# A change to a kernel

A Trainium2 kernel in raw Bass. Each change is traced through the code before it is run; then its result is given, and at the end why.

## The inputs

From the reference program:

~~~python
D_MODEL = 1024
BATCH = 1
SEQ = 256
DEPTH = 4
CHUNK = 64
QBLOCK = 128
ROPE_THETA = 10000.0
EPS = 1e-6
N_MIXERS = 3
N_A = (DEPTH + 2) // 3
N_B = (DEPTH + 1) // 3
N_C = DEPTH // 3
A_WIDTH = D_MODEL
CONV_WIDTH = 3
B_HEADS = 16
B_HEAD_DIM = 64
B_WIDTH = B_HEADS * B_HEAD_DIM
IDX_HEADS = 8
IDX_DIM = 64
IDX_ROPE_DIM = 32
TOPK_MAX = 256
B_IN_COLS = 4 * B_WIDTH + IDX_HEADS * IDX_DIM + IDX_DIM + IDX_HEADS
C_HEADS = 16
C_Q_LORA = 384
C_KV_LORA = 256
C_NOPE = 64
C_ROPE = 32
C_V = 64
C_QK = C_NOPE + C_ROPE
C_WIDTH = C_HEADS * C_V
C_IN_COLS = C_Q_LORA + C_KV_LORA + C_ROPE + C_WIDTH
DEPTH_2 = 2
N_MIXERS_2 = 2
EXPAND = 2
D_INNER = EXPAND * D_MODEL
POOL_WINDOWS = (2, 4, 8, 16)
N_POOL_GROUPS = len(POOL_WINDOWS)
POOL_GROUP_DIM = D_INNER // N_POOL_GROUPS
SB_HEADS = 16
SB_QK_DIM = 64
SB_V_DIM = D_INNER // SB_HEADS
SB_QK_WIDTH = SB_HEADS * SB_QK_DIM
Q_BLOCK = 128
RMS_EPS = 1e-6
N_POOL_LAYERS = (DEPTH_2 + 1) // 2
N_SB_LAYERS = DEPTH_2 // 2
def setup_inputs(seed=0):
    out = dict(first_inputs(seed))
    for name, value in second_inputs(seed + 1).items():
        if name != "x":
            out[name + "_2"] = value
    return out
def setup_inputs(seed=0):
    import zlib
    import numpy as np
    out = dict(_drawn_inputs(seed))
    spreads = {}
    factors = {'b_norm': 2.781,
     'b_q_norm': 8.0,
     'b_k_norm': 8.0,
     'c_norm': 8.0,
     'c_q_lat_norm': 8.0,
     'c_kv_lat_norm': 8.0,
     'c_q_norm': 8.0,
     'c_k_norm': 8.0,
     'norm_g_2': 4.042,
     'pool_scale_2': 7.192,
     'norm_f_2': 2.712}
    for name, (base, spread) in spreads.items():
        noise = np.random.default_rng([zlib.crc32(name.encode()), seed]).standard_normal(out[name].shape)
        drawn = base * np.exp(spread * noise) if base else spread * noise
        out[name] = __import__('jax').numpy.asarray(drawn.astype(out[name].dtype))
    for name, factor in factors.items():
        out[name] = (out[name] * factor).astype(out[name].dtype)
    return out
~~~

## The kernel

This version passes the check below. Parts that the changes do not touch are left out, as marked.

~~~python
from contextlib import ExitStack
import numpy as np
import concourse.bass as bass
from concourse import mybir
F32 = mybir.dt.float32
F32R = mybir.dt.float32r
I32 = mybir.dt.int32
ACT = mybir.ActivationFunctionType
ALU = mybir.AluOpType
ds = bass.ds
P = 128
D = 1024
T = 256
NK = D // P
# ... lines 15 to 26 left out
A0, B0, C0, A1, P0, S0, END = 0, 10, 22, 32, 42, 58, 74
G_A, G_CW, G_CB, G_B, G_C, G_N2, G_NF = 0, 16, 64, 80, 88, 96, 112
G_QL, G_KVL, G_BQ, G_BK, G_CQ, G_CK, G_PS = 120, 123, 125, 126, 127, 128, 129
G_COLS = 145
# ... lines 31 to 48 left out
        self.eng, self.sem, self.n, self.reg, self.per = eng, sem, 0, None, 0
# ... lines 50 to 59 left out
def build(nc, a, out):
    ctx = ExitStack()
    with ctx:
        base = [16512]
        def at(name, shape, dt, offset):
            return nc.alloc_sbuf_tensor_at(name, shape, dt, offset=offset)
        def put(name, shape, dt=F32):
            n = int(np.prod(shape[1:])) * 4
            offset = base[0]
            base[0] = (offset + n + 31) // 32 * 32
            return at(name, shape, dt, offset)
        raw = [put(f"raw{i}", [P, SLOT]) for i in range(2)]
        whi = [put(f"whi{i}", [P, SLOT], F32R) for i in range(2)]
        wlo = [put(f"wlo{i}", [P, SLOT], F32R) for i in range(2)]
# ... lines 74 to 79 stand in the diff
        sqy = at("sqy", [P, 2 * NK, T], F32, yh_at)
        arena_at = base[0]
        arena = put("arena", [P, 48, T])
        tile_bytes = 4 * T
        y2h = at("y2h", [P, NK, T], F32R, arena_at)
        y2l = at("y2l", [P, NK, T], F32R, arena_at + 8 * tile_bytes)
        ySh = at("ySh", [P, NK, T], F32R, arena_at + 32 * tile_bytes)
        ySl = [at(f"ySl{i}", [P, 4, T], F32R, arena_at + 8 * i * tile_bytes) for i in range(2)]
# ... lines 88 to 93 stand in the diff
        grow = at("grow", [P, 2, P], F32, arena_at + 22 * tile_bytes)
        vB = at("vB", [P, NT, 1024], F32, arena_at + 16 * tile_bytes)
        vC = at("vC", [P, NT, 1024], F32, arena_at + 32 * tile_bytes)
        vS = at("vS", [P, NT, 2048], F32, arena_at + 16 * tile_bytes)
        score = at("score", [P, W384], F32, arena_at + 37 * tile_bytes)
        relu = [at(f"relu{i}", [P, W384], F32, arena_at + 37 * tile_bytes + 4 * W384 * (i + 1)) for i in range(2)]
        kis = at("kis", [P, NT, P], F32, arena_at + 42 * tile_bytes)
        kif = at("kif", [72, T], F32, arena_at + 44 * tile_bytes)
        ki_b = at("ki_b", [P, NT, 32], F32, arena_at + 43 * tile_bytes)
        ang = at("ang", [P, 3, NT, 48], F32, arena_at + 28 * tile_bytes)
        trig = at("trig", [P, 2, NT, 48], F32, arena_at + 31 * tile_bytes)
        gain_b = at("gain_b", [P, 4, 64], F32, arena_at + 9 * tile_bytes)
        gain_c = at("gain_c", [P, 4, 32], F32, arena_at + 8 * tile_bytes)
        lat = at("lat", [P, NT, 640], F32, arena_at + 8 * tile_bytes)
        lat_scrap = at("lat_scrap", [P, 2, 4, W384], F32, arena_at + 13 * tile_bytes)
        kfull = [at(f"kfull{i}", [P, 8, 96], F32, arena_at + 3 * i * tile_bytes) for i in range(4)]
        qk_tab = at("qk_tab", [P, 2, 2, NT, 64], F32, arena_at + 28 * tile_bytes)
        idx_tab = at("idx_tab", [P, 2, NT, 32], F32, arena_at + 30 * tile_bytes)
        pos_i = at("pos_i", [P, NT], I32, arena_at + 30 * tile_bytes)
        pos_f = at("pos_f", [P, NT], F32, arena_at + 30 * tile_bytes + 64)
        yrow = at("yrow", [P, NT, D], F32, arena_at + 16 * tile_bytes)
        gain_f = at("gain_f", [P, D], F32, xh_at)
        final_scrap = at("final_scrap", [P, 2, D], F32, arena_at + 40 * tile_bytes)
        count = at("count", [P, 4 * T], F32, arena_at + 43 * tile_bytes)
        cst = put("cst", [P, C_COLS])
        ident, ones, tri = (cst[:, c:c + P] for c in (C_ID, C_ONE, C_TRI))
        G = put("G", [P, G_COLS])
        c_tab = put("c_tab", [P, 2, 2, NT, 32])
        hf = put("hf", [P, 3, 2, NT * HEADS])
        nf = put("nf", [P, NT * HEADS])
        mask = put("mask", [P, W384])
        pick = put("pick", [P, W384])
        r = put("r", [P, T])
        r2 = put("r2", [P, T])
        rT = put("rT", [P, 8])
        wi = put("wi", [P, NT, 8])
        top8 = put("top8", [P, 8])
        stat = put("stat", [P, 4, 4])
        work_at = base[0]
        work = put("work", [P, 6, W384])
        qraw = [at("qraw0", [P, 8, 96], F32, work_at), at("qraw1", [P, 8, 96], F32, work_at + 8 * W384),
                at("qraw2", [P, 8, 96], F32, yh_at + 5 * tile_bytes), at("qraw3", [P, 8, 96], F32, yh_at + 13 * tile_bytes)]
        qturn, qturn_v = put("qturn", [P, 8, 32]), at("qturn_v", [P, 8, 32], F32, arena_at + 44 * tile_bytes)
        krs, krt = put("krs", [P, NT, 32]), put("krt", [P, NT, 32])
        lss, lms, lfac, lscr = put("lss", [P, 8]), put("lms", [P, 4]), put("lfac", [P, 4]), put("lscr", [P, 4])
        rr, krc = put("rr", [P, NT]), put("krc", [P, NT])
# ... lines 140 to 145 stand in the diff
        def sem(name):
            if name not in sems:
                sems[name] = ctx.enter_context(nc.semaphore(name))
            return sems[name]
        landed = [sem("landed0"), sem("landed1")]
        hi_ready, lo_ready = sem("hi_ready"), sem("lo_ready")
        unit_done = sem("unit_done")
        block = ctx.enter_context(nc.Block())
        def acc_tile(s, n):
            return acc[:, 2 * s + n // 2, (n % 2) * T:(n % 2) * T + T]
        def raw_slot(j):
            n = 2 * (j % 4)
# ... lines 158 to 166 left out
        def over_heads(ap):
            return ap.rearrange("p (h d) -> p h d", h=1).broadcast_to([P, 8, ap.shape[1]])
# ... lines 169 to 173 left out
        def c_bank(e):
            return (acc[:, 0, :], acc[:, 1, :], aux[:, 2, :], aux[:, 3, :])[e % 4]
        def kv_signal(e):
            return ("kv_psum", e + 1) if e < 7 else ("unit_done", C0 + 4)
        def q_signal(e):
            return (("q_psum", 1), ("q_psum", 2), ("q_psum", 3), ("unit_done", C0 + 5),
                    ("q_psum", 4), ("unit_done", C0 + 6), ("q_psum", 5), ("unit_done", C0 + 7))[e]
        def k_square(e):
            return arena[:, 44 + e % 4, :]
        def turn_bank(i):
            if i < 12:
                return (aux[:, 0, :], aux[:, 1, :], acc[:, 2, :], acc[:, 3, :])[i % 4]
            return acc[:, 1 - i % 2, :]
# ... lines 187 to 190 left out
        def turn_out(i):
            t = 16 + 2 * i if i < 8 else 2 * (i - 8)
            return arena[0:96, t:t + 2, :], (G_CK if i < 8 else G_CQ)
        def heads96(bank):
            return bank[0:96, :].rearrange("p (n t) -> p n t", n=2)
        TOKEN_UNITS = (B0, B0 + 2, B0 + 3, B0 + 4, B0 + 5)
        TOKEN_TILES = (32, 0, 8, 4, 12)
        def turned_bank(j):
            return aux[:, 2 + j % 2, :]
        def logit_buf(h):
            return work[:, (0, 1, 4, 5)[h % 4], :], stat[:, h % 4, :]
        def stick_bank(half, t):
            return aux[:, t, :] if half else acc[:, 2 + t, :]
        HALVES = (slice(0, 512), slice(512, 1024))
        def aux_tile(n):
            return aux[:, n // 2, (n % 2) * T:(n % 2) * T + T]
        shapes = {B0 + 1: (8, 72), C0: (8, 336), C0 + 1: (8, 336), C0 + 3: (2, 2048), C0 + 4: (3, 768),
                  C0 + 5: (3, 384), C0 + 6: (3, 384)}
# ... lines 209 to 214 stand in the diff
        for first in (A0 + 8, B0 + 10, C0 + 8, A1 + 8):
            shapes[first] = shapes[first + 1] = (4, 1024)
        for first in (P0 + 12, S0 + 12):
            for u in range(first, first + 4):
                shapes[u] = (4, 1024)
        def unit_shape(u):
            return shapes.get(u, (8, 512))
        def half_cut(u):
            k, c = unit_shape(u)
            return (k + 1) // 2 * c, k * c
        def quarters(u, halves):
# ... lines 226 to 230 left out
        FILLERS = (("v", 1), ("z", 1), ("z", 2), ("v", 2), ("z", 3), ("v", 3))
        FILL = [(f, 4 * half, 4) for f in range(6) for half in range(2)]
        FILLED = (2, 4, 6, 8, 10, 12)
        def free_slot(eng, u):
            eng.wait_ge(lo_ready, 2 * u - 2)
        @block.sync
        def _(sp):
            def load(u, pieces):
                if u >= 2:
                    free_slot(sp, u)
                for dst, src in pieces:
                    sp.dma_start(dst, src).then_inc(landed[u % 2], 16)
# ... lines 243 to 246 left out
            def plain(u, w, k0, c0):
                k, c = unit_shape(u)
# ... lines 249 to 254 left out
            def conv_layer(u0, j):
# ... lines 256 to 260 left out
                def whole(dst, f, signal):
                    to = dst[:, :].rearrange("p (k c) -> p k c", k=8)
                    for s in range(4):
                        sp.dma_start(to[:, :, s * P:s * P + P], src[s][:, :, f * P:f * P + P]).then_inc(signal, 16)
                def step(b, f, guard):
                    dst = slot(b, 8, 512)
                    if guard is not None:
                        sp.wait_ge(lo_ready, guard)
# ... lines 269 to 322 left out
            sp.wait_ge(unit_done, S0 + 12)
# ... lines 324 to 330 left out
        def _(act):
            me = Chain(act, sem("act_chain"))
            A = nc.scalar.activation
            def small_inputs(first):
# ... lines 335 to 345 left out
                for dst, src in others:
                    act.dma_start(dst, src).then_inc(sem("grow_in"), 16)
# ... lines 348 to 354 left out
            def first_quarter(u, q):
                c = slice(1024 * q, 1024 * q + 1024)
                act.wait_ge(sem(f"first_in{q}" if u == 0 else f"second_in{q}"), 32)
                A(whi[u][:, c], raw[u][:, c], ACT.Copy).then_inc(sem("first_hi") if q % 2 == 0 else hi_ready, 1)
            def split_half(b, lo, hi, third=False):
                A(whi[b][:, lo:hi], (raw_third if third else raw[b])[:, lo:hi], ACT.Copy).then_inc(hi_ready, 1)
            def split_quarter(u, q):
                if q == 0:
                    act.wait_ge(landed[u % 2], 64 * (u // 2))
                    act.wait_ge(unit_done, u - 1)
# ... lines 365 to 370 left out
            def split(u, part=(0, 1)):
                cut, end = half_cut(u)
                if 0 in part:
                    act.wait_ge(landed[u % 2], 64 * (u // 2))
                    if u >= 2:
                        act.wait_ge(unit_done, u - 1)
# ... lines 377 to 398 left out
            def y_high(count, dst, src):
                act.wait_ge(sem("y_ready"), count)
                A(dst, src, ACT.Copy).then_inc(sem("yh_ready"), 1)
            y_count = [0]
            def conv_layer(u0, m):
                cgS, zr, sz, yA = (arena[:, n, :] for n in (10, 12, 14, 17))
                def step(b, i, j, u):
                    act.wait_ge(unit_done, u + 1)
                    A(cgS, acc_tile(b, 1), ACT.Copy).then_inc(sem("cg_ready"), 1)
# ... lines 408 to 413 left out
                    act.wait_ge(sem("y_ready"), y0 + j + 1)
                    A(yh[:, ds(j, 1), :], yA, ACT.Copy).then_inc(sem("yh_ready"), 1)
# ... lines 416 to 436 left out
            def first_half(u):
                act.wait_ge(landed[u % 2], 64 * (u // 2))
                act.wait_ge(unit_done, u - 1)
                for q in range(2):
                    c = slice(1024 * q, 1024 * q + 1024)
                    A(whi[u % 2][:, c], raw[u % 2][:, c], ACT.Copy).then_inc(hi_ready if q else sem("quarter_hi"), 1)
            act.wait_ge(unit_done, B0 + 1)
            for t in range(NT):
                A(raw_slot(t), acc[:, t, :], ACT.Copy).then_inc(sem("tok_raw"), 1)
            first_half(B0 + 2)
            root(1, log=True)
            def token_raw(e):
                act.wait_ge(unit_done, TOKEN_UNITS[e] + 1)
# ... lines 450 to 472 left out
            act.wait_ge(unit_done, B0 + 2)
            A(kif[:, :], acc[0:72, 2, 0:T], ACT.Copy).then_inc(sem("ki_flat"), 1)
# ... lines 475 to 482 left out
            A(arena[:, 36, :], aux[:, 0, 0:T], ACT.Copy).then_inc(sem("ki_out"), 1)
            token_out(0)
            token_raw(1)
            for h in range(8):
# ... lines 487 to 489 left out
                A(relu[h % 2][:, :], aux[:, h % 2, 0:W384], ACT.Relu).then_inc(sem("idx_relu"), 1)
# ... lines 491 to 514 left out
            def values(v, u, n, s):
                act.wait_ge(unit_done, u + 1)
# ... lines 517 to 522 left out
            def silu(t, n, count):
                act.wait_ge(sem("z_raw"), count)
                A(arena[:, t:t + n, :], arena[:, t:t + n, :], ACT.Silu).then_inc(sem("z_ready"), 1)
            tanhs = [0]
            def half_tanh(t, count):
                act.wait_ge(sem("z_raw"), count)
# ... lines 529 to 531 left out
                A(tz[:, :, :], arena[:, t:t + 2, :], ACT.Tanh).then_inc(sem("tanh_ready"), 1)
# ... lines 533 to 576 left out
            def turn_copy(i):
                act.wait_ge(sem("head_turned"), i + 1)
                dst, gain = turn_out(i)
                A(dst, heads96(turn_bank(i)), ACT.Copy, scale=G[0:96, gain:gain + 1]).then_inc(sem("turn_out_a"), 1)
            def log_root(src, dst, wait, count, signal):
                act.wait_ge(sem(wait), count)
                me.link(A(dst, src, ACT.Ln))
                A(dst, dst, ACT.Exp, scale=-0.5).then_inc(sem(signal), 1)
# ... lines 585 to 593 left out
            act.wait_ge(unit_done, C0 + 2)
# ... lines 595 to 602 left out
            A(lat[:, 0, 0:336], acc[:, 2, 0:336], ACT.Copy, scale=lfac[:, 2:3]).then_inc(sem("lat_a"), 1)
# ... lines 604 to 610 left out
            for c in range(4):
# ... lines 612 to 615 left out
                A(kfull[2 * (c // 2)][:, h:h + 4, 0:64], src[:, :, 0:64], ACT.Copy).then_inc(sem("k_raw_a"), 1)
# ... lines 617 to 628 left out
            for c in range(4):
# ... lines 630 to 633 left out
                A(qraw[2 * g][:, h:h + 4, :], src, ACT.Copy).then_inc(sem("q_out_a"), 1)
# ... lines 635 to 657 left out
            softmax_heads(1)
            split(A1)
            renorm(3, G_A + 8)
            split(A1 + 1)
            root(3)
            conv_layer(A1, 3)
            nc.scalar.preload_act_table_set("natural_log_exp_and_others")
            renorm(4, G_N2)
            split(P0 + 1, (0,))
            root(4, log=True)
            split(P0 + 1, (1,))
            def pooled_high(g):
# ... lines 670 to 675 stand in the diff
                    split(P0 + i + 2)
                    if g < 3:
                        pooled_high(g)
                    act.wait_ge(sem("z_raw"), 4 + g + 1)
                    A(arena[:, 39:43, :], arena[:, 39:43, :], ACT.Silu).then_inc(sem("z_ready"), 1)
                else:
                    y_count[0] += 1
                    dst = (yh if g < 2 else y2h)[:, 4 * (g % 2):4 * (g % 2) + 4, :]
                    split(P0 + i + 2, (0, 1) if g == 2 else (0,))
                    if g == 2:
                        pooled_high(3)
                    y_high(y_count[0], dst, arena[:, 39:43, :])
                    if g != 2:
                        split(P0 + i + 2, (1,))
            split(P0 + 14)
            split(P0 + 15)
# ... lines 692 to 703 left out
            for i in range(HEADS + 1):
                if i in FILLED:
                    kind, n = FILLERS[FILLED.index(i)]
                    if kind == "v":
# ... lines 708 to 755 left out
        def _(dve):
            me = Chain(dve, sem("dve_chain"))
            V = nc.vector
            TT, TS, STT = V.tensor_tensor, V.tensor_scalar, V.scalar_tensor_tensor
            def split_half(b, lo, hi, third=False):
                TT(wlo[b][:, lo:hi], (raw_third if third else raw[b])[:, lo:hi], whi[b][:, lo:hi].bitcast(F32),
                   ALU.subtract).then_inc(lo_ready, 1)
            def first_quarter(u, q):
# ... lines 764 to 768 left out
                TT(wlo[u][:, c], raw[u][:, c], whi[u][:, c].bitcast(F32), ALU.subtract)\
                    .then_inc(sem("first_lo") if q % 2 == 0 else lo_ready, 1)
            def split_quarter(u, q):
# ... lines 772 to 778 left out
                if q % 2:
                    ins.then_inc(lo_ready, 1)
# ... lines 781 to 790 left out
            def renorm(m, gain):
                for c in range(5):
                    if c < 4:
# ... lines 794 to 797 left out
                        elif m:
                            dve.wait_ge(unit_done, (A0, B0, C0, A1, P0, S0, END)[m])
                        dst = xT[:, 2 * c:2 * c + 2, :]
                        src = (acc[:, 2 + c, :] if c < 2 else aux[:, c - 2, :]) if m in (2, 3) else aux[:, c, :]
                        src = src.rearrange("p (n t) -> p n t", n=2)
                        if m == 0:
                            V.tensor_copy(dst, src).then_inc(sem("x_ready"), 1)
                        else:
                            TT(dst, src, dst, ALU.add).then_inc(sem("x_ready"), 1)
                    if c and gain is not None:
                        dve.wait_ge(sem("x_ready"), 4 * m + c)
                        for n in (2 * c - 2, 2 * c - 1):
                            dve.wait_ge(sem("xh_ready"), 8 * m + n + 1)
                            STT(xl[:, n, :], xT[:, n, :], G[:, gain + n:gain + n + 1], xh[:, n, :].bitcast(F32),
# ... lines 812 to 814 left out
            def token_squares(m):
                dve.wait_ge(sem("sq_ready"), 2 * m + 2)
                me.link(TT(arena[:, 0:4, :], arena[:, 0:4, :], arena[:, 4:8, :], ALU.add))
                me.link(TT(arena[:, 0:2, :], arena[:, 0:2, :], arena[:, 2:4, :], ALU.add))
                TT(arena[:, 0, :], arena[:, 0, :], arena[:, 1, :], ALU.add).then_inc(sem("sq_sum"), 1)
            def newton(x, ms, t):
                me.link(TT(t, x, x, ALU.mult))
                me.link(STT(t, t, -0.5, ms, ALU.mult, ALU.mult))
                return STT(x, t, 1.5, x, ALU.add, ALU.mult)
            def factor(m, square=False, spread=True, log=False):
                dve.wait_ge(sem("ssq_done"), m + 1)
                TS(rT[:, 0:2], aux[:, 0, 0:2], 1.0 / D, EPS, ALU.mult, ALU.add).then_inc(sem("ms_ready"), 1)
                dve.wait_ge(sem("ms_ready"), m + 1)
                dve.wait_ge(sem("sd_ready"), m + 1)
                if not log:
                    me.link(V.reciprocal(rT[:, 4:6], rT[:, 2:4]))
# ... lines 831 to 839 stand in the diff
                return ap.rearrange("p (n t) -> p n t", n=2)
            rb = r[:, :].rearrange("p (n t) -> p n t", n=1).broadcast_to([P, 2, T])
            def take(u, t, name, scale=None, s=None, space=acc):
                dve.wait_ge(unit_done, u + 1)
                for c in range(2):
                    src, dst = two(space[:, 2 * (u % 2 if s is None else s) + c, :]), arena[:, t + 2 * c:t + 2 * c + 2, :]
                    if scale is None:
                        ins = TT(dst, src, rb, ALU.mult)
                    else:
                        ins = STT(dst, src, scale, rb, ALU.mult, ALU.mult)
                ins.then_inc(sem(name), 1)
            V.memset(pick[:, 0:P], 1.0).then_inc(sem("warm_ready"), 1)
            dve.wait_ge(sem("ga_psum"), 1)
            me.link(V.tensor_copy(G[:, 0:16], acc[:, 3, 0:16]))
# ... lines 854 to 858 left out
            V.tensor_copy(G[:, 16:G_COLS], aux[:, 2, 16:G_COLS]).then_inc(sem("g_ready"), 1)
            dve.wait_ge(sem("g_ready"), 1)
            factor(0, square=True)
            def conv_layer(u0, j2, k):
                cgS, u0t, zr, bgr, sz, c1, g, yA = (arena[:, n, :] for n in (10, 11, 12, 13, 14, 15, 16, 17))
                w0 = G_CW + 24 * j2
                def col(n, j):
                    return G[:, ds(j + n, 1)]
                def step(b, j, u):
                    dve.wait_ge(unit_done, u + 1)
                    TT(zr, acc_tile(b, 3), r[:, :], ALU.mult).then_inc(sem("zr_ready"), 1)
                    dve.wait_ge(sem("cg_ready"), j + (8 * k + 1))
                    TT(u0t, cgS, acc_tile(b, 2), ALU.mult).then_inc(sem("u0_ready"), 1)
                    TT(bgr, acc_tile(b, 0), r[:, :], ALU.mult).then_inc(sem("acc_free"), 1)
# ... lines 873 to 876 left out
                    me.link(TS(c1, upad[:, 2:T + 2], col(w0 + 16, j), col(G_CB + 8 * j2, j), ALU.mult, ALU.add))
                    me.link(STT(c1, upad[:, 1:T + 1], col(w0 + 8, j), c1, ALU.mult, ALU.add))
                    me.link(STT(c1, upad[:, 0:T], col(w0, j), c1, ALU.mult, ALU.add))
# ... lines 880 to 882 left out
                    TT(yA, c1, g, ALU.mult).then_inc(sem("y_ready"), 1)
# ... lines 884 to 894 left out
            def mean_square(m):
                dve.wait_ge(sem("ssq_done"), m + 1)
                TS(rT[:, 0:2], aux[:, 0, 0:2], 1.0 / D, EPS, ALU.mult, ALU.add).then_inc(sem("ms_ready"), 1)
            def first_half(u):
                for q in range(2):
# ... lines 900 to 904 left out
                    TT(wlo[u % 2][:, c], raw[u % 2][:, c], whi[u % 2][:, c].bitcast(F32), ALU.subtract)\
                        .then_inc(lo_ready if q else sem("quarter_lo"), 1)
# ... lines 907 to 934 left out
            def half_mean(g):
                dve.wait_ge(sem("square_used"), 4 * g + 4)
                TS(half_heads(0, g), half_heads(0, g), 1 / 64, EPS, ALU.mult, ALU.add).then_inc(sem("hmB_ready"), 1)
# ... lines 938 to 1028 left out
            def gate(t, z0, o, n, gates):
# ... lines 1030 to 1032 left out
                TT(ytmp[:, :], o, arena[:, z0 + t, :], ALU.mult).then_inc(sem("y_ready"), 1)
# ... lines 1034 to 1083 left out
            def turn_copy(i):
                dve.wait_ge(sem("head_turned"), i + 1)
                dst, gain = turn_out(i)
                TS(dst, heads96(turn_bank(i)), G[0:96, gain:gain + 1], None, ALU.mult).then_inc(sem("turn_out_v"), 1)
# ... lines 1088 to 1102 left out
            TS(lms[:, :], lms[:, :], EPS, None, ALU.add).then_inc(sem("lat_ms"), 1)
# ... lines 1104 to 1113 left out
            TS(lat[:, 1, 0:336], acc[:, 3, 0:336], lfac[:, 3:4], None, ALU.mult).then_inc(sem("lat_v"), 1)
# ... lines 1115 to 1135 left out
            for c in range(4):
# ... lines 1137 to 1151 left out
                if c % 2:
                    g = c // 2
                    dve.wait_ge(sem("k_summed"), 4 * g + 4)
                    for t in range(NT):
                        ins = TS(c_heads(0, 1, g)[:, t, :], c_heads(0, 1, g)[:, t, :], 1 / 96, krc[:, t:t + 1],
                                 ALU.mult, ALU.add)
                    ins.then_inc(sem("k_ms"), 1)
            split(C0 + 5)
            for c in range(4):
# ... lines 1161 to 1168 left out
                for t in range(NT):
                    dve.wait_ge(sem("q_squared"), 2 * c + t + 1)
                    V.tensor_reduce(hf[:, 0, 0, HEADS * t + 4 * c:HEADS * t + 4 * c + 4],
                                    work[:, 4 + t, :].rearrange("p (h d) -> p h d", d=96), mybir.AxisListType.X, ALU.add)\
                        .then_inc(sem("q_summed"), 1)
                if c % 2:
                    dve.wait_ge(sem("q_summed"), 4 * g + 4)
                    TS(c_heads(0, 0, g), c_heads(0, 0, g), 1 / 96, EPS, ALU.mult, ALU.add).then_inc(sem("q_ms"), 1)
# ... lines 1177 to 1190 left out
            TT(q, q, qturn_v[:, :, :], ALU.add).then_inc(sem("q_done_v"), 1)
            split_quarter(C0 + 7, 0)
            q_factor(0)
            split_quarter(C0 + 7, 1)
            softmax_heads(1, mask, 40)
            split(A1)
            renorm(3, G_A + 8)
            split(A1 + 1)
            factor(3, square=True)
            conv_layer(A1, 1, 1)
            gate_n[0] = 32
            split(A1 + 10)
            renorm(4, G_N2)
            token_squares(4)
# ... lines 1205 to 1212 stand in the diff
                hi, lo = (yh, yl) if g < 2 else (y2h, y2l)
                TT(lo[:, rows, :], arena[:, 39:43, :], hi[:, rows, :].bitcast(F32), ALU.subtract)\
                    .then_inc(sem("yl_ready"), 1)
            for i, (kind, g) in enumerate(POOL_UNITS):
                dve.wait_ge(unit_done, P0 + i + 1)
                psum = [two(acc[:, 2 * (i % 2) + c, :]) for c in range(2)]
# ... lines 1219 to 1242 stand in the diff
            pool_y_low(3)
            split(P0 + 14)
            split(P0 + 15)
            split(S0)
            renorm(5, G_N2 + 8)
            split(S0 + 1)
            factor(5)
            take(S0, 0, "sb_raw", 0.125)
            split(S0 + 2)
            take(S0 + 1, 8, "sb_raw")
            split(S0 + 3)
# ... lines 1254 to 1257 left out
            take(S0 + 4, 32, "z_raw")
            split(S0 + 6)
            dve.wait_ge(sem("stick_in"), 16)
            for i in range(HEADS + 3):
                if 1 <= i <= HEADS:
# ... lines 1263 to 1265 left out
                    STT(l, work[:, h % 2, :], 0.0, l, ALU.max, ALU.add).then_inc(sem("sp_ready"), 1)
                if i in FILLED:
                    kind, n = FILLERS[FILLED.index(i)]
                    if kind == "z":
                        take(S0 + 6 + FILLED.index(i), 32 + 4 * n, "z_raw", s=1)
                if i < HEADS:
# ... lines 1272 to 1274 left out
                    TT(work[:, i % 2, :], aux[:, i % 2, 0:W384], mask[:, :], ALU.add).then_inc(sem("zs_ready"), 1)
# ... lines 1276 to 1279 left out
                if 1 <= i <= HEADS:
                    h = i - 1
                    dve.wait_ge(sem("c_psum"), h + 1)
                    TT(work[:, h % 2, :], work[:, h % 2, :], aux[:, 2 + h % 2, 0:W384], ALU.subtract)\
                        .then_inc(sem("expo_ready"), 1)
                if i >= 3:
# ... lines 1286 to 1289 left out
                    TT(ytmp[:, :], acc[:, h % 2, 0:T], arena[:, 32 + h, :], ALU.mult).then_inc(sem("y_ready"), 1)
# ... lines 1291 to 1299 left out
            for t in range(NT):
# ... lines 1301 to 1305 left out
                STT(ms, lss[:, 2 * t + 1:2 * t + 2], 1.0 / D, part, ALU.mult, ALU.add).then_inc(sem("ms_ready"), 1)
# ... lines 1307 to 1314 left out
        def _(pool):
            TT, TS = nc.gpsimd.tensor_tensor, nc.gpsimd.tensor_scalar
# ... lines 1317 to 1321 left out
            for n, name in enumerate(("b_q_norm", "b_k_norm")):
                pool.dma_start(gain_b[:, n, :], a[name].broadcast_to([P, 64])).then_inc(sem("gain_in"), 16)
            for n, name in enumerate(("c_q_norm", "c_k_norm")):
                pool.dma_start(gain_c[:, n, :], a[name][:, 64:96].broadcast_to([P, 32])).then_inc(sem("gain_in"), 16)
            pool.dma_start(mask[:, :], a["chunk_mask"]).then_inc(sem("mask_in"), 16)
            yl_n = [0]
            def y_low(dst, src, high):
                yl_n[0] += 1
                pool.wait_ge(sem("yh_ready"), yl_n[0])
                TT(dst, src, high.bitcast(F32), ALU.subtract).then_inc(sem("yl_ready"), 1)
            def conv_layer(k):
                cgS, u0t, zr, bgr, sz, c1, g, yA = (arena[:, n, :] for n in (10, 11, 12, 13, 14, 15, 16, 17))
                if k == 1:
                    pool.wait_ge(sem("x_ready"), 13)
                    pool.dma_start(count[:, :], a["counts"].broadcast_to([P, 4 * T])).then_inc(sem("count_in"), 16)
# ... lines 1337 to 1366 left out
            def token_squares(m):
# ... lines 1368 to 1370 left out
                TT(arena[:, 0, :], arena[:, 0, :], arena[:, 1, :], ALU.add).then_inc(sem("sq_sum"), 1)
# ... lines 1372 to 1423 left out
            def y_parts(hi, lo):
                pool.wait_ge(sem("y_ready"), yl_n[0] + 1)
# ... lines 1426 to 1447 left out
            for g in range(2):
                for t in range(NT - g):
# ... lines 1450 to 1455 left out
                    TT(q, q, qturn[:, :, :], ALU.add).then_inc(sem("q_done"), 1)
# ... lines 1457 to 1465 left out
            mid = slice(16, 16 + T)
            pool.wait_ge(sem("pad_clear"), 1)
            for g in range(4):
                pool.wait_ge(sem("xb_taken"), 2 * g + 2)
                src = 0
                for n in range(ORDER[g] + 1):
                    w, lo = 2 ** n, 2 ** (n + 1) - 1
                    dst = 1 + n % 2
# ... lines 1474 to 1479 left out
                TT(pad[2][:, :, mid], pad[src][:, :, mid], pad[0][:, :, mid], ALU.subtract).then_inc(sem("pooled"), 1)
                pool.wait_ge(sem("ph_ready"), g + 1)
                TT(pl[:, :, :], pad[2][:, :, mid], ph[:, :, :].bitcast(F32), ALU.subtract).then_inc(sem("pl_ready"), 1)
# ... lines 1483 to 1491 left out
        def _(pe):
            def mm(out_, lhsT, rhs, start, stop=False):
                return nc.tensor.matmul(out_, lhsT, rhs, start=start, stop=stop, skip_group_check=True)
# ... lines 1495 to 1498 left out
            def w_view(u, k, c):
                return (whi[u % 2][:, 0:k * c].rearrange("p (k c) -> p k c", k=k),
                        wlo[u % 2][:, 0:k * c].rearrange("p (k c) -> p k c", k=k))
            def unit(u, tiles, h, l, before=None, k0=0, first=True, part=None):
                K, C = unit_shape(u)
                wh, wl = w_view(u, K, C)
                ka, kn = part or (0, K)
                for k in range(ka, ka + kn):
                    if u < 2 and k % 4 == 0:
                        pe.wait_ge(sem("first_lo"), 2 * u + k // 4 + 1)
                    if u < 2 and k % 4 == 2:
                        pe.wait_ge(lo_ready, 2 * u + k // 4 + 1)
                    if u == C0 + 7 and k in (0, 2):
                        pe.wait_ge(lo_ready if k else sem("quarter_lo"), 2 * u + 1 if k else 2)
                    elif u >= 2 and k == 0:
                        pe.wait_ge(lo_ready, 2 * u + 1)
                    if u >= 2 and k == (K + 1) // 2:
                        pe.wait_ge(lo_ready, 2 * u + 2)
                    if before:
                        before(k)
                    for n, (o, c, m) in enumerate(tiles):
                        ins = three(o, wh[:, k, c:c + m], wl[:, k, c:c + m], h[:, k0 + k, :], l[:, k0 + k, :],
                                    first and k == 0 and n % 2 == 0)
                if ka + kn == K:
                    ins.then_inc(unit_done, 1)
            def in_tiles(s):
                return [(acc_tile(s, n), P * n, P) for n in range(4)]
            def x_wait(m):
                def before(k):
                    pe.wait_ge(sem("xl_ready"), 8 * m + k + 1)
                    if k == 6 and m == 0:
                        transpose_parameters()
                        pe.wait_ge(sem("cst_in"), 16)
# ... lines 1532 to 1544 left out
            def spread_late(m):
                def before(k):
                    if k == 1:
                        square_sums(m)
                    if k == (5 if m == 5 else 4):
                        spread(m)
# ... lines 1551 to 1556 left out
            def out_unit(u, k0, h, l, wait, first):
                unit(u, [(aux_tile(n), P * n, P) for n in range(NK)], h, l, wait, k0=k0, first=first)
            def last_out_unit(u, k0, h, l, before):
                wh, wl = w_view(u, 4, 1024)
                pe.wait_ge(lo_ready, 2 * u + 2)
# ... lines 1562 to 1568 left out
                ins.then_inc(unit_done, 1)
# ... lines 1570 to 1588 left out
            def transpose_parameters():
# ... lines 1590 to 1592 left out
                nc.tensor.transpose(aux[:, 2, P:P + 18], grow[0:18, 1, :], ident[0:18, 0:18]).then_inc(sem("g_psum"), 1)
# ... lines 1594 to 1596 left out
            def conv_layer(u0, m, k, y0):
                unit(u0, in_tiles(0), xh, xl, x_wait(m))
                unit(u0 + 1, in_tiles(1), xh, xl, spread_late(m))
                whv, wlv = zip(*(w_view(b, 8, 512) for b in range(2)))
                with pe.Fori(1, 4) as i:
                    for b in range(2):
                        pe.wait_ge(sem("acc_free"), i * 2 + (8 * k + b - 1))
                        for kt in range(8):
                            if kt in (0, 4):
                                pe.wait_ge(lo_ready, i * 4 + (2 * (u0 + b) + 1 + kt // 4))
# ... lines 1607 to 1610 left out
                        ins.then_inc(unit_done, 1)
                out_pair(u0 + 8, y0)
            conv_layer(A0, 0, 0, 0)
            def token_unit(u, before=None, part=(0, 8)):
                k_, c_ = unit_shape(u)
                wh, wl = w_view(u, k_, c_)
                for k in range(part[0], part[0] + part[1]):
                    if u == B0 + 2 and k in (0, 2):
                        pe.wait_ge(lo_ready if k else sem("quarter_lo"), 2 * u + 1 if k else 1)
                    elif k in (0, 4):
                        pe.wait_ge(lo_ready, 2 * u + 1 + k // 4)
# ... lines 1622 to 1627 left out
                if sum(part) == 8:
                    ins.then_inc(unit_done, 1)
# ... lines 1630 to 1638 left out
            def spread_at(m, at):
                def before(k):
                    if k == at:
                        spread(m)
# ... lines 1643 to 1646 left out
            def taken(name, count):
                pe.wait_ge(sem(name), count)
# ... lines 1649 to 1663 left out
            def index_scores(h):
# ... lines 1665 to 1672 left out
                mm(o[:, P:W384], arena[rows, t, P:T], arena[rows, 36, :], True).then_inc(sem("idx_s"), 1)
# ... lines 1674 to 1681 left out
            def turn_at(at):
                def before(k):
                    if k in at:
                        turn_tokens(at[k])
# ... lines 1686 to 1702 left out
            def v_unit(u, s, k0=0, kn=8):
                wh, wl = w_view(u, 8, 512)
                for k in range(k0, k0 + kn):
                    if k in (0, 4):
                        pe.wait_ge(lo_ready, 2 * u + 1 + k // 4)
# ... lines 1708 to 1711 left out
                if k0 + kn == 8:
                    ins.then_inc(unit_done, 1)
# ... lines 1714 to 1733 left out
            def attention_out(u, y0, k, half):
                wh, wl = w_view(u, 4, 1024)
                if k % 2 == 0:
                    pe.wait_ge(lo_ready, 2 * u + 1 + k // 2)
# ... lines 1738 to 1742 left out
                if k == 3 and half == 1:
                    ins.then_inc(unit_done, 1)
# ... lines 1745 to 1766 left out
            def paired_heads(layer, q, k, v, filler):
                h0 = HEADS * layer
                for j in range(HEADS // 2 + 2):
                    if j < HEADS // 2:
# ... lines 1771 to 1776 left out
                        for i in (2 * j, 2 * j + 1):
                            mm(aux[:, i % 2, P:W384], q(i)[:, P:T], k(i), True).then_inc(sem("s_psum"), 1)
                    if j >= 2:
                        t = j - 2
                        pe.wait_ge(sem("pt_ready"), h0 + 2 * t + 2)
                        if t:
                            pe.wait_ge(sem("y_ready"), 8 + 8 * layer + t)
# ... lines 1784 to 1806 left out
            def attention_last_out(u, y0):
                for k in range(2, 4):
                    attention_out(u, y0, k, 1)
                wh, wl = w_view(u + 1, 4, 1024)
                pe.wait_ge(lo_ready, 2 * u + 4)
# ... lines 1812 to 1818 left out
                ins.then_inc(unit_done, 1)
# ... lines 1820 to 1841 left out
            unit(C0 + 2, [(aux_tile(4 + n), P * n, P) for n in range(4)], xh, xl, latent_turns)
            def latent_event(e, u, n0, kn, c, width):
                wh, wl = w_view(u, *unit_shape(u))
                tok = slice(e % 2 * P, e % 2 * P + P)
                for k in range(kn):
                    if c == 0 and e % 2 == 0 and k in (0, (kn + 1) // 2):
                        pe.wait_ge(lo_ready, 2 * u + 1 + (k > 0))
                    ins = three(c_bank(e)[:, 0:width], yh[:, n0 + k, tok], yl[:, n0 + k, tok], wh[:, k, c:c + width],
                                wl[:, k, c:c + width], k == 0)
                return ins
            taken("latl_ready", 2)
            for e in range(8):
                if e == 2:
                    taken("z_raw", 3)
# ... lines 1856 to 1877 left out
                turn_heads(i)
            def mla_heads_filler(f):
                if f == 0:
                    taken("q_done", 3)
                    taken("q_done_v", 1)
                mla_filler(f)
            paired_heads(1, lambda h: arena[0:96, h, :], lambda h: arena[0:96, 16 + h, :], vC, mla_heads_filler)
            attention_last_out(C0 + 8, 16)
            conv_layer(A1, 3, 1, 24)
            def pool_first(k):
                x_wait(4)(k)
                if k == 5:
# ... lines 1890 to 1904 stand in the diff
                         lambda kt, h=h: pe.wait_ge(sem("yl_ready"), 32 + h + 1), h == 0)
            last_out_unit(P0 + 15, 4, y2h, y2l, lambda: pe.wait_ge(sem("yl_ready"), 36))
            unit(S0, in_tiles(0), xh, xl, x_wait(5))
            unit(S0 + 1, in_tiles(1), xh, xl, spread_late(5))
            taken("sb_raw", 1)
            unit(S0 + 2, in_tiles(0), xh, xl)
            taken("sb_raw", 2)
            unit(S0 + 3, in_tiles(1), xh, xl)
            taken("sb_raw", 3)
            unit(S0 + 4, in_tiles(0), xh, xl)
            taken("sb_raw", 4)
            v_unit(S0 + 5, 1)
# ... lines 1917 to 1923 left out
            def stick_out(u, kt, half, tiles=range(NT)):
                wh, wl = w_view(u, 4, 1024)
                if half == 0 and kt % 2 == 0:
                    pe.wait_ge(lo_ready, 2 * u + 1 + kt // 2)
# ... lines 1928 to 1932 left out
                for t in tiles:
                    tok = slice(t * P, t * P + P)
                    ins = three(stick_bank(half, t), hi[:, tok], lo[:, tok], wh[:, kt, HALVES[half]], wl[:, kt, HALVES[half]],
                                False)
                if kt == 3 and half == 1 and u < S0 + 15:
                    ins.then_inc(unit_done, 1)
                if kt == 3 and u == S0 + 15:
                    ins.then_inc(sem("out_psum"), 1)
            for i in range(HEADS + 2):
                if i < HEADS and i % 2 == 0:
                    if i:
                        pe.wait_ge(sem("zs_ready"), i)
                    for h in (i, i + 1):
                        mm(aux[:, h % 2, 0:T], k(h)[:, 0:P], q(h), True)
                    for h in (i, i + 1):
                        mm(aux[:, h % 2, T:W384], k(h)[:, P:T], q(h)[:, P:T], True).then_inc(sem("z_psum"), 1)
                if 1 <= i <= HEADS:
# ... lines 1950 to 1953 left out
                    o, sp = aux[:, 2 + h % 2, :], work[:, 2 + h % 2, :]
                    mm(o[:, 0:T], tri, sp[:, 0:T], True)
                    mm(o[:, P:T], ones, sp[:, T:W384], False)
                    mm(o[:, T:W384], tri, sp[:, T:W384], False).then_inc(sem("c_psum"), 1)
                if i < len(FILL):
                    f, k0, kn = FILL[i]
                    if k0 == 0:
                        kind, n = FILLERS[f - 1] if f else ("v", 0)
# ... lines 1962 to 1977 left out
                if i >= 2:
# ... lines 1979 to 1981 left out
                    if h >= 2:
                        pe.wait_ge(sem("y_ready"), 36 + h - 1)
# ... lines 1984 to 1987 left out
                    mm(o[:, P:T], vS[:, 1, P * h:P * h + P], w[:, T:W384], False).then_inc(sem("sb_pv"), 1)
# ... lines 1989 to 1991 left out
            pe.wait_ge(sem("y_ready"), 52)
# ... lines 1993 to 2017 left out
~~~

## The check

Each version is built for the chip and then run in the instruction-level simulator with its race detector on. The run must end, and the outputs must be finite and agree with the reference within bounds. A version can fail by a data race, a semaphore race, a deadlock, NaN or inf, wrong values, a read of memory that it has not written, or a refusal by the build. The simulator fills memory that was never written with NaN and refuses most reads of bytes that still belong to an earlier tile.

## Change 1, to the kernel above

~~~diff
--- before.py
+++ after.py
@@ -74,6 +74,7 @@
         xT = put("xT", [P, NK, T])
         xh_at = base[0]
         xh, xl = put("xh", [P, NK, T], F32R), put("xl", [P, NK, T], F32R)
+        xhl = at("xhl", [P, 2, NK, T], F32R, xh_at)
         yh_at = base[0]
         yh, yl = put("yh", [P, NK, T], F32R), put("yl", [P, NK, T], F32R)
         sqx = at("sqx", [P, 2 * NK, T], F32, xh_at)
@@ -88,6 +89,7 @@
         pad = [at(f"pad{i}", [P, 4, T + 16], F32, arena_at + (16 + 5 * i) * tile_bytes) for i in range(3)]
         ph = at("ph", [P, 4, T], F32R, arena_at + 31 * tile_bytes)
         pl = at("pl", [P, 4, T], F32R, arena_at + 35 * tile_bytes)
+        phl = at("phl", [P, 2, 4, T], F32R, arena_at + 31 * tile_bytes)
         raw_third = at("raw_third", [P, SLOT], F32, arena_at + 32 * tile_bytes)
         upad = at("upad", [P, T + 2], F32, arena_at + 18 * tile_bytes)
         xrow = at("xrow", [P, NT, D], F32, arena_at)
@@ -140,6 +142,7 @@
         ytmp = put("ytmp", [P, T])
         tz = put("tz", [P, 2, T])
         assert base[0] <= 229344, base[0]
+        pool_sum = at("pool_sum", [P, 4, T], F32, work_at)
         acc = ctx.enter_context(nc.psum_tensor("acc", [P, 4, 512], F32))
         aux = ctx.enter_context(nc.psum_tensor("aux", [P, 4, 512], F32))
         sems = {}
@@ -209,6 +212,7 @@
         ORDER = (2, 3, 1, 0)
         POOL_UNITS = [("x", 0), ("z", 0), ("x", 1), ("mix", 0), ("z", 1), ("x", 2), ("mix", 1), ("z", 2), ("x", 3),
                       ("mix", 2), ("z", 3), ("mix", 3)]
+        WHOLE_BANKS = 10
         for i, (kind, g) in enumerate(POOL_UNITS):
             if kind == "mix":
                 shapes[P0 + i] = (4, 512)
@@ -670,6 +674,13 @@
                 act.wait_ge(sem("pooled"), g + 1)
                 A(ph[:, :, :], pad[2][:, :, 16:16 + T], ACT.Copy).then_inc(sem("ph_ready"), 1)
             for i, (kind, g) in enumerate(POOL_UNITS):
+                if i < WHOLE_BANKS:
+                    act.wait_ge(unit_done, P0 + i + 1)
+                    if i:
+                        act.wait_ge(sem("pool_freed"), i)
+                    if i and POOL_UNITS[i - 1][0] == "mix":
+                        act.wait_ge(sem("y_ready"), 32 + POOL_UNITS[i - 1][1] + 1)
+                    A(pool_sum[:, :, :], (acc, aux)[i % 2][:, :, T:2 * T], ACT.Copy).then_inc(sem("xl_part"), 1)
                 if kind == "x":
                     split(P0 + i + 2)
                 elif kind == "z":
@@ -831,9 +842,11 @@
                 newton(rT[:, 4:6], rT[:, 0:2], rT[:, 6:8]).then_inc(sem("rt_ready"), 1)
                 if spread:
                     spread_copy(m, square)
-            def spread_copy(m, square=False):
+            def spread_copy(m, square=False, taken=None):
                 dve.wait_ge(sem("r_psum"), m + 1)
                 me.link(V.tensor_copy(r[:, :], aux[:, 1, 0:T]))
+                if taken:
+                    dve.sem_inc(sem(taken), 1)
                 if square:
                     TT(r2[:, :], r[:, :], r[:, :], ALU.mult).then_inc(sem("r2_ready"), 1)
             def two(ap):
@@ -1205,8 +1218,14 @@
             split(P0 + 1, (0,))
             factor(4, spread=False, log=True)
             split(P0 + 1, (1,))
-            spread_copy(4)
+            spread_copy(4, taken="r_taken")
             mid = slice(16, 16 + T)
+            rb4 = r[:, :].rearrange("p (n t) -> p n t", n=1).broadcast_to([P, 4, T])
+            def pool_halves(i, dst):
+                bank = (acc, aux)[i % 2]
+                dve.wait_ge(sem("xl_part"), i + 1)
+                TT(dst, bank[:, :, 0:T], pool_sum[:, :, :], ALU.add).then_inc(sem("pool_freed"), 1)
+                dve.wait_ge(sem("pool_freed"), i + 1)
             def pool_y_low(g):
                 dve.wait_ge(sem("yh_ready"), 32 + g + 1)
                 rows = slice(4 * (g % 2), 4 * (g % 2) + 4)
@@ -1219,24 +1238,31 @@
                 if kind == "x":
                     if g:
                         dve.wait_ge(sem("pooled"), g)
-                    for c in range(2):
-                        ins = TT(pad[0][:, 2 * c:2 * c + 2, mid], psum[c], rb, ALU.mult)
-                        ins.then_inc(sem("xb_taken"), 1)
+                    xb = pad[0][:, :, mid]
+                    pool_halves(i, xb)
+                    TT(xb, xb, rb4, ALU.mult).then_inc(sem("xb_taken"), 2)
                     split(P0 + i + 2)
                 elif kind == "z":
                     split(P0 + i + 2)
                     if g:
                         pool_y_low(g - 1)
                         dve.wait_ge(sem("yl_ready"), 32 + g)
-                    for c in range(2):
-                        ins = TT(arena[:, 39 + 2 * c:41 + 2 * c, :], psum[c], rb, ALU.mult)
-                    ins.then_inc(sem("z_raw"), 1)
+                    z = arena[:, 39:43, :]
+                    if i < WHOLE_BANKS:
+                        pool_halves(i, z)
+                        TT(z, z, rb4, ALU.mult).then_inc(sem("z_raw"), 1)
+                    else:
+                        for c in range(2):
+                            ins = TT(arena[:, 39 + 2 * c:41 + 2 * c, :], psum[c], rb, ALU.mult)
+                        ins.then_inc(sem("z_raw"), 1)
                 else:
+                    if i < WHOLE_BANKS:
+                        pool_halves(i, pool_sum[:, :, :])
                     dve.wait_ge(sem("z_ready"), g + 1)
                     for n in range(4):
                         c = G_PS + 4 * ORDER[g] + n
-                        ins = STT(arena[:, 39 + n, :], acc_tile(i % 2, n), G[:, c:c + 1], arena[:, 39 + n, :],
-                                  ALU.mult, ALU.mult)
+                        ins = STT(arena[:, 39 + n, :], pool_sum[:, n, :] if i < WHOLE_BANKS else acc_tile(i % 2, n),
+                                  G[:, c:c + 1], arena[:, 39 + n, :], ALU.mult, ALU.mult)
                     ins.then_inc(sem("y_ready"), 1)
                     gate_n[0] += 1
                     split(P0 + i + 2)
@@ -1890,15 +1916,31 @@
                     square_sums(4)
                 if k == 7:
                     spread(4)
+            def pool_unit(u, i, both, before=None):
+                K, C = unit_shape(u)
+                wh, wl = w_view(u, K, C)
+                bank = (acc, aux)[i % 2]
+                for k in range(K):
+                    if k in (0, K // 2):
+                        pe.wait_ge(lo_ready, 2 * u + 1 + (k > 0))
+                    if before:
+                        before(k)
+                    for n in (2, 3, 0, 1):
+                        if i == 1 and k == 0 and n == 1:
+                            taken("r_taken", 1)
+                        c = slice(P * n, P * n + P)
+                        mm(bank[:, n, :].rearrange("p (a t) -> p a t", a=2), wh[:, k, c], both[:, :, k, :], k == 0)
+                        ins = mm(bank[:, n, 0:T], wl[:, k, c], both[:, 0, k, :], False)
+                ins.then_inc(unit_done, 1)
             for i, (kind, g) in enumerate(POOL_UNITS):
-                if i >= 2:
-                    kind2, g2 = POOL_UNITS[i - 2]
-                    taken(*{"x": ("xb_taken", 2 * g2 + 2), "z": ("z_raw", 4 + g2 + 1),
-                            "mix": ("y_ready", 32 + g2 + 1)}[kind2])
+                if 2 <= i < WHOLE_BANKS + 2:
+                    taken("pool_freed", i - 1)
                 if kind == "mix":
                     taken("pl_ready", g + 1)
-                unit(P0 + i, in_tiles(i % 2), *((ph, pl) if kind == "mix" else (xh, xl)),
-                     pool_first if i == 0 else None)
+                if i < WHOLE_BANKS:
+                    pool_unit(P0 + i, i, phl if kind == "mix" else xhl, pool_first if i == 0 else None)
+                else:
+                    unit(P0 + i, in_tiles(i % 2), *((ph, pl) if kind == "mix" else (xh, xl)))
             for h in range(3):
                 src = (yh, yl) if h < 2 else (y2h, y2l)
                 out_unit(P0 + 12 + h, 4 * (h % 2), *src,
~~~

### Trace

1. The hunks in order.
- `xhl` [P,2,8,256] F32R at `xh_at`.
- `phl` [P,2,4,256] F32R at arena tile 31.
- `pool_sum` [P,4,256] F32 at `work_at`.
- `WHOLE_BANKS = 10`.
- ACT: a copy of `T:2*T` of four banks into `pool_sum`, with waits on `unit_done`, `pool_freed` and `y_ready`; it increments `xl_part`.
- DVE: `spread_copy` gains `sem_inc` on `r_taken`; `rb4` and `pool_halves` are added; the x, z and mix branches are rewritten.
- PE: `pool_unit` uses all of acc or all of aux; the old per-kind waits become `pool_freed`.

2. Do the views cover the right bytes? `xh` is 8·256·4 = 8192 bytes and `put` rounds to 32, so `xl` starts at `xh_at + 8192`. Index 1 of `xhl` therefore is `xl`. `ph` is tiles 31 to 34 and `pl` 35 to 38, so `phl[:, 1]` is `pl`. All are F32R. The bytes are written under `xh`, `xl`, `ph` and `pl`; the first read of `xhl` follows `xl_ready` 33+k in `x_wait(4)`, and that of `phl` follows `taken("pl_ready", g + 1)`. `pool_sum` is 4096 bytes inside the 9216 of `work`, so no space is added.

3. Is the matmul legal and the sum right? `mm(bank[:, n, :]..., wh, both[:, :, k, :], k == 0)` streams 2×256 = 512 columns into 512 fp32, exactly one bank, the limit the Trainium skill's PSUM page gives. At k=0 its start flag clears that bank and writes wh·hi in 0:256 and wh·lo in 256:512. The next matmul adds wl·hi to 0:256 with no start. Later k accumulate. No other group shares a bank. Adding the halves gives the three products; none is lost.

4. Weight waits. For x and z, K=8: `lo_ready` 2u+1 at k=0 and 2u+2 at k=4, as `unit` has with (K+1)//2 = 4. For mix, K=4, the second is at k=2. They match the halves from `half_cut`.

5. Unit 0 now writes acc banks 2 and 3, which the old unit 0 did not. Can A1's conv readers still hold them? PE first waits on `xl_ready` 33, raised by `renorm(4)`, which itself adds A1's output. That output needed every conv y, and each y depends on zr, bgr and u0. The ACT copy into `cgS` is covered by `cg_ready`. All reads of acc precede.

6. Unit 1 (i=1) writes aux banks in the order 2, 3, 0, 1. Banks 2 and 3 were last read in `renorm(4)` at c=2 and 3, before the final `xl_ready`, and unit 0 consumed all eight. Bank 0 holds the square sums that `factor` reads before `ms_ready`; the root and the spread at k=7 of unit 0 depend on that. Bank 1 holds the spread row, and n=1 at k=0 waits on `taken("r_taken", 1)`. The bodies of `spread` and `square_sums` are left out.

7. Does `r_taken` mean that the copy has finished? A plain increment from the sequencer would not: the PSUM page warns that a trailing sequencer instruction can fire before earlier engine work completes. Here the copy is inside `me.link(...)`. The body of `link` is left out, yet `newton` uses it between a write of `t` and its read, so it must hold the queue. The increment stands after that hold. One increment, one wait of 1.

8. Can the new wait cycle? DVE reaches `spread_copy` after `split(P0 + 1, (1,))` and needs `r_psum` from k=7 of unit 0. Nothing there depends on unit 1. No cycle.

9. Trips of `pool_sum`. At i=0 ACT waits for unit 0, copies, and `xl_part` = 1; DVE waits 1, adds, and `pool_freed` = 1. At i=1 ACT waits `pool_freed` 1 before overwriting. At i=3 (mix 0) DVE writes the sum into `pool_sum`, so `pool_freed` 4 comes before the STTs read it. Does i=4 overwrite it too soon? `POOL_UNITS[3]` is mix, so ACT also waits `y_ready` 33, raised by the last STT. i=7 waits 34 likewise. i=9 is mix 2 and i=10 has no ACT copy. The overwrite closes.

10. Bank reuse in PE. Unit 2 waits `pool_freed` 1, unit 9 waits 8, unit 10 waits 9, unit 11 waits 10. Each covers the earlier use two units back, and DVE's `xl_part` wait carries ACT's read too. Unit 10 uses acc banks 0 and 1, last held by unit 8, freed at 9. Unit 11 uses acc 2 and 3, also freed at 9. Output unit P0+12 uses aux, held by unit 9, freed at 10, already waited. ACT and DVE never read a bank at once: DVE follows `xl_part`, and ACT's next unit follows `pool_freed`.

11. Removed waits. PE no longer waits on `xb_taken`, `z_raw` or `y_ready` for banks; `pool_freed` replaces the PSUM role for whole-bank units. The SBUF destinations keep theirs: x waits `pooled` g before writing `pad[0]`; z waits `yl_ready` 32+g and `yh_ready` through `pool_y_low`. `xb_taken` rises by 2 in one step, and Pool waits 2g+2, so the counts agree. The in-place multiplies follow `pool_freed` i+1.

12. Queue cycles. At z, DVE splits first, which needs ACT's split; ACT issued its copy before that with only `pool_freed` i, given by DVE at the previous unit. At mix, DVE needs `z_ready` g+1 from an earlier ACT iteration; ACT's `y_high` then gets `y_ready`, and DVE's split gets both hi halves. `pooled_high(1)` at i=4 follows a split waiting for mix 0's completion, so `ph` and `pl` are not rewritten under PE. At i=9 `pooled_high(3)` follows mix 2 the same way. No loop appears.

13. Operands and older users of `work`. Each add has one PSUM input and one SBUF input. The engine-details page says trn2 reads several PSUM banks in one instruction. The earlier users of `work` in `softmax_heads` feed outputs that precede unit 0's completion; S0's first write of `work` is DVE's own, after mix 2.

14. No fault stands. The riskiest access is unit 1's write into aux bank 1, closed by `taken("r_taken", 1)` behind the linked copy; next is the copy over mix sums, closed by the `y_ready` wait. The remaining doubt is the unseen bodies of `link` and `spread` and the F32R views written under other names. The forecast is a pass.

Verdict before the run: it passes the check (chance of passing: 82 in 100).

### Result

The version read memory that it had not written, or went out of bounds.

~~~text
RuntimeError: Attempt to read data for sbuf tensor xhl_58 (id: 15) accessed memory that's potentially conflicting with
  - xh_56 (line 65, 
~~~

## Trying a fix

The message, cut after "(line 65,", refuses a read through `xhl_58` (id 15) because the bytes conflict with `xh_56`. Line 65 is attached to `xh_56`. `put` allocates `xh` and `xl`; ACT and DVE fill them under those names, as `renorm(4)` shows for `xl`. The added `at("xhl", ...)` makes a third tensor at `xh_at` that nothing writes, and `pool_unit` reads it as `both[:, :, k, :]`. Matching addresses, dtype and semaphores do not transfer ownership of the bytes. `phl` repeats the slip: `ph` and `pl` are written, and the mix units would read `phl`. A repair must give writers and reader one tensor. Slicing both halves from the joint tensor does that at the definitions and keeps the 512-column matmul.

~~~diff
--- before.py
+++ after.py
@@ -74,6 +74,6 @@
         xT = put("xT", [P, NK, T])
         xh_at = base[0]
-        xh, xl = put("xh", [P, NK, T], F32R), put("xl", [P, NK, T], F32R)
-        xhl = at("xhl", [P, 2, NK, T], F32R, xh_at)
+        xhl = put("xhl", [P, 2, NK, T], F32R)
+        xh, xl = (xhl[:, n, :, :] for n in range(2))
         yh_at = base[0]
         yh, yl = put("yh", [P, NK, T], F32R), put("yl", [P, NK, T], F32R)
@@ -88,7 +88,6 @@
         ySl = [at(f"ySl{i}", [P, 4, T], F32R, arena_at + 8 * i * tile_bytes) for i in range(2)]
         pad = [at(f"pad{i}", [P, 4, T + 16], F32, arena_at + (16 + 5 * i) * tile_bytes) for i in range(3)]
-        ph = at("ph", [P, 4, T], F32R, arena_at + 31 * tile_bytes)
-        pl = at("pl", [P, 4, T], F32R, arena_at + 35 * tile_bytes)
         phl = at("phl", [P, 2, 4, T], F32R, arena_at + 31 * tile_bytes)
+        ph, pl = (phl[:, n, :, :] for n in range(2))
         raw_third = at("raw_third", [P, SLOT], F32, arena_at + 32 * tile_bytes)
         upad = at("upad", [P, T + 2], F32, arena_at + 18 * tile_bytes)
~~~

Writers and `pool_unit` now name the same tensors, so both joint reads find bytes their own tensor owns. `put` still takes 2·8·256·4 = 16384 bytes, so addresses and the space total stay. No semaphore count moves. The new risk is a left-out line that needs `xh` to be a tensor rather than a slice; the printed uses only index it. A race in the whole-bank units, hidden by the early stop, is the other risk. A pass is likely. Chance of passing: 84 in 100.

The patched version passed the check.

The run confirms that slicing `xh`, `xl`, `ph` and `pl` from joint tensors satisfies the check; the patched version was not run on a chip. Offsets, instructions and waits are unchanged, so the patch only quiets the check and gives up nothing of the change. No run tested the `phl` hunk alone. The cause's statement that ACT fills `xh` rests on left-out lines; no printed line writes `xh`.

## Why change 1 failed

The deciding rule comes from the check's text: the simulator "refuses most reads of bytes that still belong to an earlier tile". Bytes belong to the tensor under whose name they were written, so order and address do not suffice. Before the change, `unit` took `xh`, `xl`, `ph` and `pl` as separate operands, each read under its own name. By the code's offsets a chip would read the same values; only the checker objects.

The trace in hindsight. Step 2 went wrong. It said "The bytes are written under `xh`, `xl`, `ph` and `pl`; the first read of `xhl` follows `xl_ready` 33+k", and closed on address arithmetic and order. It had the two facts that decide the case, writes under one name and a read under another, and assumed that such a read is accepted. Other overlays such as `sqx` over `xh_at` are no precedent unless they too are read without being written under their own name. Step 14's "No fault stands" was therefore false; it listed "the F32R views written under other names" as a doubt and still forecast a pass. Step 12 has a slip that did not decide the case: ACT's copy at a z unit does not wait "with only `pool_freed` i", since it also waits on `unit_done` and, at i=4 and i=7, on the `y_ready` counts 33 and 34 that step 9 names.

The riskiest places that step 14 named, the wait on `r_taken` and the `y_ready` wait, were not what the run met, and the patched version passed with both unchanged.

To carry over. When a change reads bytes through a second tensor placed by offset over another, check that the bytes are written under that tensor's own name before its first read; this simulator refuses most such reads otherwise, even where address and order are right.
